# A change to a kernel

A Trainium2 kernel in Tile. Each change is traced through the code before it is run; then its result is given, and at the end why.

## The inputs

From the reference program:

~~~python
D_MODEL = 1024
BATCH = 1
SEQ = 512
DEPTH = 2
GRID_W = 64
HEAD_DIM = 64
A_HEADS = 8
A_KV_HEADS = 2
B_HEADS = 8
B_KV_HEADS = 2
C_HEADS = D_MODEL // HEAD_DIM
Q_BLOCK = 128
WINDOW = 128
NA_KH = 8
NA_KW = 16
MEM_TOKENS = 256
MEM_HEADS = 4
MEM_HEAD_DIM = D_MODEL // MEM_HEADS
D_FF = 256 * ((8 * D_MODEL // 3 + 255) // 256)
ROPE_THETA = 10000.0
LN_EPS = 1e-5
RMS_EPS = 1e-6
ALPHA = (2.0 * DEPTH) ** 0.25
BETA = (8.0 * DEPTH) ** -0.25
N_EVEN = (DEPTH + 1) // 2
N_ODD = DEPTH // 2
A_Q = A_HEADS * HEAD_DIM
A_KV = A_KV_HEADS * HEAD_DIM
B_Q = B_HEADS * HEAD_DIM
B_KV = B_KV_HEADS * HEAD_DIM
AB_IN = A_Q + 2 * A_KV + B_Q + 2 * B_KV
AB_OUT = (A_HEADS + B_HEADS) * HEAD_DIM
AB_SPLITS = [A_Q, A_Q + A_KV, A_Q + 2 * A_KV, A_Q + 2 * A_KV + B_Q, A_Q + 2 * A_KV + B_Q + B_KV]
C_WIDTH = C_HEADS * HEAD_DIM
kernel_name = "hybrid_axial_window_neighbourhood_encoder"
_drawn_inputs = setup_inputs
def setup_inputs(seed: int = 0) -> dict:
    key = jax.random.key(seed)
    ks = jax.random.split(key, 20)
    nrm = jax.random.normal
    f32 = jnp.float32
    d_sc = D_MODEL ** -0.5
    return {
        "x": nrm(ks[0], (BATCH, SEQ, D_MODEL), f32),
        "mem": nrm(ks[1], (BATCH, MEM_TOKENS, D_MODEL), f32),
        "ln_g": 1.0 + 0.02 * nrm(ks[2], (DEPTH, 4, D_MODEL), f32),
        "ln_b": 0.02 * nrm(ks[3], (DEPTH, 4, D_MODEL), f32),
        "ffn_w_gate": nrm(ks[4], (DEPTH, 2, D_MODEL, D_FF), f32) * d_sc,
        "ffn_w_up": nrm(ks[5], (DEPTH, 2, D_MODEL, D_FF), f32) * d_sc,
        "ffn_w_down": nrm(ks[6], (DEPTH, 2, D_FF, D_MODEL), f32) * (D_FF ** -0.5) * BETA,
        "ab_w_in": nrm(ks[7], (N_EVEN, D_MODEL, AB_IN), f32) * d_sc,
        "ab_w_out": nrm(ks[8], (N_EVEN, AB_OUT, D_MODEL), f32) * (AB_OUT ** -0.5) * BETA,
        "ab_q_gain": 1.0 + 0.02 * nrm(ks[9], (N_EVEN, HEAD_DIM), f32),
        "ab_k_gain": 1.0 + 0.02 * nrm(ks[10], (N_EVEN, HEAD_DIM), f32),
        "ab_sink": 0.5 * nrm(ks[11], (N_EVEN, B_HEADS), f32),
        "c_w_in": nrm(ks[12], (N_ODD, D_MODEL, 3 * C_WIDTH), f32) * d_sc,
        "c_w_out": nrm(ks[13], (N_ODD, C_WIDTH, D_MODEL), f32) * (C_WIDTH ** -0.5) * BETA,
        "c_rpb": 0.1 * nrm(ks[14], (N_ODD, C_HEADS, 2 * NA_KH - 1, 2 * NA_KW - 1), f32),
        "mem_w_q": nrm(ks[15], (DEPTH, D_MODEL, D_MODEL), f32) * d_sc,
        "mem_w_kv": nrm(ks[16], (DEPTH, D_MODEL, 2 * D_MODEL), f32) * d_sc,
        "mem_w_o": nrm(ks[17], (DEPTH, D_MODEL, D_MODEL), f32) * d_sc * BETA,
    }
def setup_inputs(seed=0):
    import zlib
    import numpy as np
    out = dict(_drawn_inputs(seed))
    spreads = {}
    factors = {'ab_q_gain': 8.0, 'ab_k_gain': 8.0, 'ab_sink': 8.0, 'c_rpb': 8.0}
    for name, (base, spread) in spreads.items():
        noise = np.random.default_rng([zlib.crc32(name.encode()), seed]).standard_normal(out[name].shape)
        drawn = base * np.exp(spread * noise) if base else spread * noise
        out[name] = __import__('jax').numpy.asarray(drawn.astype(out[name].dtype))
    for name, factor in factors.items():
        out[name] = (out[name] * factor).astype(out[name].dtype)
    return out
~~~

## The kernel

This version passes the check below. Parts that the changes do not touch are left out, as marked.

~~~python
import heapq
import math
from contextlib import ExitStack
import numpy as np
import concourse.bass as bass
import concourse.tile as tile
from concourse import mybir
from concourse._compat import with_exitstack
from concourse.masks import make_identity
F32 = mybir.dt.float32
F32R = mybir.dt.float32r
BF16 = mybir.dt.bfloat16
I32 = mybir.dt.int32
AF = mybir.ActivationFunctionType
ALU = mybir.AluOpType
AX = mybir.AxisListType
P = 128
ADDED = (2, 4)
D = 1024
S = 512
NT = S // P
KB = D // P
DFF = 2816
MEM = 256
GRID_W = 64
ROWS = S // GRID_W
ALPHA = 4.0 ** 0.25
LN_EPS = 1e-5
RMS_EPS = 1e-6
BIG = 1e30
C_BLOCKS = [(0, 24, 0), (8, 32, 1), (24, 32, 1), (40, 24, 2)]
BIAS_W = 32
BIAS_L, BIAS_R = 8, 8
class Op:
    __slots__ = ("engine", "ns", "call", "deps", "users", "wait", "ready", "end", "frees", "index", "rank", "dma")
class Space:
    def __init__(self, bufs):
        self.free = [0.0] * bufs
        self.queue = []
        self.next = 0
class Recorder:
    def __init__(self, graph, name):
        self.graph, self.name = graph, name
    def __getattr__(self, method):
        return lambda *args, **kw: self.graph.record(self.name, method, args, kw)
class Graph:
    LATENCY = {"tensor": 55.0, "vector": 36.0, "scalar": 36.0, "gpsimd": 85.0, "sync": 60.0}
    PATIENT = ("vector", "scalar")
    ENGINES = ("tensor", "vector", "scalar", "gpsimd", "sync")
    def __init__(self, tc):
        self.tc, self.nc = tc, tc.nc
        self.ops, self.spaces, self.tiles = [], {}, {}
        for e in self.ENGINES:
            setattr(self, e, Recorder(self, e))
        self.banks, self.after = None, None
    def tile(self, pool, shape, dtype, tag, name, bufs):
        space = self.spaces.setdefault(tag, Space(bufs))
        t = pool.tile(shape, dtype, tag=tag, name=name, bufs=bufs)
        key = t[:].tensor.name
        info = {"space": space, "users": set(), "log": [], "bank": pool is self.banks}
        self.tiles[key] = info
        space.queue.append(info)
        return t
    @staticmethod
    def extent(ap):
        dims = [list(d) for d in ap.ap]
        step = abs(dims[0][0]) or 1
        p0, lo = divmod(ap.offset, step)
        inner = [d for d in dims[1:] if d[1] > 1 and d[0] != 0]
        lo += sum(d[0] * (d[1] - 1) for d in inner if d[0] < 0)
        inner = sorted((abs(d[0]), d[1]) for d in inner)
        size = 1
        while inner and inner[0][0] <= size:
            size += inner[0][0] * (inner[0][1] - 1)
            inner.pop(0)
        runs = [lo]
        for stride, n in inner:
            runs = [r + stride * i for r in runs for i in range(n)]
        if len(runs) > 16:
            runs, size = [min(runs)], max(runs) + size - min(runs)
        return p0, p0 + dims[0][1], tuple((r, r + size) for r in sorted(runs))
    @staticmethod
    def cost(engine, method, out, ins, kw):
        n = 1
        for d in (out if method != "tensor_reduce" else ins[0]).ap[1:]:
            n *= d[1]
        wide = any(z.space == bass.MemoryType.PSUM for z in ins + [out]) if engine != "sync" else False
        if method == "dma_start":
            return max(n * out.ap[0][1] * 4 / 300.0, 600.0) if engine == "sync" else 600.0
        if engine == "tensor":
            return max((n + 32) / 2.4, 110)
        small = sum(1 for z in ins if z.ap[-1][1] == 1 and n > 1)
        if engine == "vector":
            if method in ("tensor_copy", "tensor_scalar") and not wide:
                n = n / 2
            return n / 0.96 + 152 + 60 * (small > 0) + 83 * ("accum_out" in kw)
        if engine == "scalar":
            return n / 1.2 + (165 if wide else 195) + 95 * small + 190 * ("accum_out" in kw)
        return n * {"tensor_scalar": 2.85, "memset": 0.9}.get(method, 2.2) + {"memset": 60}.get(method, 180)
    def record(self, engine, method, args, kw):
        kw = dict(kw)
        aps = [z for z in list(args) + list(kw.values()) if hasattr(z, "tensor")]
        outs = [kw[k] for k in ("out", "accum_out") if k in kw]
        if "out" not in kw:
            outs.insert(0, args[0])
# ... lines 106 to 113 left out
        if self.after and engine in self.after[1]:
            op.deps.add(self.after[0])
        for z, writes in [(z, False) for z in ins] + [(z, True) for z in outs]:
            info = self.tiles.get(z.tensor.name)
            if info is None:
                continue
            p0, p1, runs = self.extent(z)
            opens = writes and kw.get("start", False)
            keep = []
            for q, w, a0, a1, other in info["log"]:
# ... lines 124 to 135 left out
    def emit(self):
# ... lines 137 to 148 left out
        def release(op, t):
            op.ready = max(op.ready, t)
            op.wait -= 1
            if op.wait == 0:
                heapq.heappush(heaps[op.engine], (op.ready, op.rank, op.index, op))
        def grant(space):
            while space.next < len(space.queue) and space.free:
                info = space.queue[space.next]
                space.next += 1
                if info["users"]:
                    t = heapq.heappop(space.free)
                    for op in info["users"]:
                        release(op, t)
        def arrive(e):
            while heaps[e] and heaps[e][0][0] <= now[e]:
                _, rank, i, op = heapq.heappop(heaps[e])
                heapq.heappush(ready[e], (rank, i, op))
# ... lines 166 to 172 left out
        while done < len(self.ops):
# ... lines 174 to 199 left out
            now[e] = t + op.ns
            late = {"sync": 2600.0, "tensor": 165.0}.get(e, 5000.0 if op.dma else 0.0)
            end = now[e] + late
            done += 1
            for u in op.users:
                release(u, now[e] if e == u.engine and not op.dma else end + self.LATENCY[u.engine])
            touched = set()
            for info in op.frees:
                info["left"] -= 1
                info["at"] = max(info.get("at", 0.0), end)
                if info["left"] == 0:
                    heapq.heappush(info["space"].free, info["at"] + 60.0)
                    touched.add(info["space"])
            for space in touched:
                grant(space)
class Kernel:
    def __init__(self, ctx, tc, a, out):
        self.tc, self.a, self.out = tc, a, out
        self.nc = Graph(tc)
        pool = lambda name, bufs, **kw: ctx.enter_context(tc.tile_pool(name=name, bufs=bufs, **kw))
        self.cst = pool("cst", 1)
        self.big = pool("big", 1)
        self.t2p = pool("t2p", 1)
        self.slp = pool("slp", 1)
        self.sm = pool("sm", 8)
        self.psp = self.nc.banks = pool("psp", 8, space=bass.MemoryType.PSUM)
        self.dram = pool("dram", 1, space=bass.MemoryType.DRAM)
        self.n = 0
        self.keep = False
    def name(self, s):
        self.n += 1
        return f"{s}_{self.n}"
    BUFS = {"t2": 14, "slab": 31, "a": 3, "d": 2, "t": 3}
    def tile(self, pool, shape, dt, tag, bufs=None):
        return self.nc.tile(pool, shape, dt, tag, self.name(tag), bufs or self.BUFS.get(tag, 1))
    def t2(self, dt=F32R, shape=(P, 512)):
        return self.tile(self.t2p, list(shape), dt, "t2")
    def slab(self, dt=F32R, shape=(P, 1024)):
        return self.tile(self.slp, list(shape), dt, "slab")
    def pair(self):
        z = self.slab(F32R, (P, 2, 512))
        return z[:, 0, :], z[:, 1, :]
    def ps(self, tag):
        return self.tile(self.psp, [P, 512], F32, tag)
    def small(self, n, tag, bufs=8):
        return self.tile(self.sm, [P, n], F32, tag, bufs)
    def split(self, src, hi, lo, scale=None):
        nc = self.nc
        if scale is None:
            nc.scalar.copy(hi, src)
            nc.vector.tensor_tensor(out=lo, in0=src, in1=hi.bitcast(F32), op=ALU.subtract)
        else:
            nc.scalar.activation(hi, src, AF.Copy, scale=scale)
            nc.vector.scalar_tensor_tensor(
                out=lo, in0=src, scalar=scale, in1=hi.bitcast(F32), op0=ALU.mult, op1=ALU.subtract
            )
    def mm3(self, ps, st, mv, first, last, **kw):
        mm = self.nc.tensor.matmul
        mm(ps, st[0], mv[0], start=first, stop=False, **kw)
        mm(ps, st[0], mv[1], start=False, stop=False, **kw)
        mm(ps, st[1], mv[0], start=False, stop=last, **kw)
    def wide(self, raw, shape, added=False):
        nc = self.nc
        hi, lo = self.slab(F32R, (P, *shape)), self.slab(F32R, (P, *shape))
        nc.scalar.copy(hi, raw)
        if added:
            nc.scalar.activation(lo, raw, AF.Copy, scale=-1.0)
            nc.gpsimd.dma_start(out=lo, in_=raw, accum_op=ALU.add)
        else:
            nc.vector.tensor_tensor(out=lo, in0=raw, in1=hi.bitcast(F32), op=ALU.subtract)
        return hi, lo
    def weights(self, srcs, shape, added=False):
        raw = self.slab(F32, (P, *shape))
        for part, src in srcs:
            self.nc.sync.dma_start(out=part(raw), in_=src)
        return self.wide(raw, shape, added)
    def w_block(self, w, r0, nr, c0, nc_, added=False):
        src = w[r0 : r0 + nr * P, c0 : c0 + nc_].rearrange("(k p) f -> p k f", p=P)
        return self.weights([(lambda r: r, src)], (nr, nc_), added)
    def w_cols(self, w, c0, added=False):
        return [self.w_block(w, 512 * i, 4, c0, 256, added) for i in range(2)]
    def w_cols512(self, w, c0, added=False):
        return [self.w_block(w, 256 * i, 2, c0, 512, added) for i in range(4)]
    def w_rows(self, w, r0, c0=None, added=False):
        if c0 is not None:
            hi, lo = self.w_block(w, r0, 2, c0, 512, added)
            return [(hi[:, b], lo[:, b]) for b in range(2)]
        got = [self.w_block(w, r0 + P * b, 1, 0, D, added) for b in range(2)]
        return [(hi[:, 0], lo[:, 0]) for hi, lo in got]
    def w_rows_pairs(self, w, r0, c0=None, added=False):
        def block(b, n, cols):
            srcs = []
            for s in range(2):
                r = r0 + 256 * s + 64 * b
                srcs.append(
                    (lambda z, s=s: z[64 * s : 64 * s + 64], w[r : r + 64 * n, cols].rearrange("(b p) f -> p b f", p=64))
                )
            return self.weights(srcs, (n, cols.stop - cols.start), added)
        if c0 is None:
            return [(hi[:, 0], lo[:, 0]) for hi, lo in (block(b, 1, slice(0, D)) for b in range(2))]
        return block(0, 2, slice(c0, c0 + 512))
    def rsqrt(self, sums, n, tag, mean, eps):
        nc = self.nc
        y = self.small(n, tag + "y")
        nc.vector.tensor_scalar(y, sums, mean, eps, ALU.mult, ALU.add)
        nc.gpsimd.tensor_tensor(out=y, in0=y, in1=self.nhalf[:, :n], op=ALU.pow)
        return y
    def to_features(self, t):
# ... lines 308 to 310 left out
        for q in range(2):
# ... lines 312 to 317 left out
            if self.keep:
                if t % 2 == 0:
                    self.quarters[q, t // 2] = self.slab(F32, (P, 4, 256))
                nc.scalar.copy(self.quarters[q, t // 2][:, :, (t % 2) * P : (t % 2) * P + P], ps.rearrange("p (k n) -> p k n", k=4))
    def mix(self, dst, x, y, op, engine="vector"):
        getattr(self.nc, engine).tensor_tensor(out=dst, in0=x, in1=y, op=op)
        return dst
    def mixed_features(self):
        b, quarter = self.quarters, lambda: self.slab(F32, (P, 4, 256))
        t1 = self.mix(quarter(), b[0, 1], b[0, 0], ALU.subtract)
        t2 = self.mix(quarter(), b[1, 1], t1, ALU.subtract)
        part = lambda k, n: [z[:, 4 * k : 4 * k + 4, 256 * n : 256 * n + 256] for z in (self.xh, self.xl)]
        self.right = {1: part(0, 0), 2: part(1, 0), 3: part(1, 1)}
        self.right[6] = self.wide(t2, (4, 256))
        self.right[5] = self.wide(t1, (4, 256))
        t3 = self.mix(b[0, 1], b[1, 1], b[0, 1], ALU.subtract)
        self.right[7] = self.wide(t3, (4, 256))
        t4 = self.mix(b[1, 0], b[1, 0], t2, ALU.subtract)
        self.right[4] = part(0, 1)
        self.split(t4, *self.right[4])
    def xT(self, k, lo, hi):
        return self.xh[:, k, lo:hi], self.xl[:, k, lo:hi]
    def load_ln(self, i):
        got = []
        for name in ("ln_g", "ln_b"):
            z = self.slab(F32)
            self.nc.gpsimd.dma_start(out=z, in_=self.a[name][i : i + 1, :].broadcast_to([P, D]))
            got.append(z)
        return got
    def layer_norm(self, t, st, gb):
        nc = self.nc
        g, b = gb
        x = self.x[t]
        nmu = self.small(1, "nmu")
        nc.vector.tensor_scalar(nmu, st[:, 0:1], st[:, 1:2], -1.0 / D, ALU.add, ALU.mult)
        var = self.small(1, "var")
        nc.scalar.activation(self.junk, x, AF.Square, bias=nmu, scale=1.0, accum_out=var)
        y = self.slab(F32)
        nc.vector.scalar_tensor_tensor(out=y, in0=x, scalar=nmu, in1=g, op0=ALU.add, op1=ALU.mult)
        r = self.rsqrt(var, 1, "ln", 1.0 / D, LN_EPS / ALPHA**2)
        nc.vector.scalar_tensor_tensor(out=x, in0=y, scalar=r, in1=b, op0=ALU.mult, op1=ALU.add)
    def down_bank(self, acts, wts, t, h, coef, tag="d"):
        ps = self.ps(tag)
        for i, (act, w) in enumerate(zip(acts, wts)):
            self.mm3(ps, [z[:, t * P : (t + 1) * P] for z in act], w, i == 0, i == len(acts) - 1)
        v = self.x[t][:, h * 512 : (h + 1) * 512]
        self.nc.vector.scalar_tensor_tensor(out=v, in0=ps, scalar=coef, in1=v, op0=ALU.mult, op1=ALU.add)
    def down(self, acts, wts, coef, ln=None):
        nc = self.nc
        n = len(acts)
        for t in range(NT):
            st = self.small(2, "st") if ln else None
            for h in range(2):
                ps = self.ps("d")
                for i in range(n):
                    a = [z[:, t * P : (t + 1) * P] for z in acts[i]]
                    w = [z[:, h * 512 : (h + 1) * 512] for z in wts[i]]
                    self.mm3(ps, a, w, i == 0, i == n - 1)
                v = self.x[t][:, h * 512 : (h + 1) * 512]
                acc = {"accum_out": st[:, h : h + 1]} if ln else {}
                nc.vector.scalar_tensor_tensor(out=v, in0=ps, scalar=coef, in1=v, op0=ALU.mult, op1=ALU.add, **acc)
            if ln:
                self.layer_norm(t, st, ln["gb"])
                self.keep = ln["keep"]
                if ln["last"]:
                    dst = self.out.rearrange("(r c) d -> c r d", c=GRID_W)[16 * t : 16 * t + 16]
                    nc.sync.dma_start(out=dst, in_=self.x[t])
                else:
                    self.to_features(t)
    def project(self, w, b, ps, lo, hi):
        for k in range(KB):
            st = [z[:, k % 4, b * P : (b + 1) * P] for z in w[k // 4]]
            self.mm3(ps[:, lo:hi], st, self.xT(k, lo, hi), k == 0, k == KB - 1)
    def gated(self, pg, pu, n=512, dst=None):
        nc = self.nc
        sg = self.t2(F32)
        nc.scalar.activation(sg[:, :n], pg, AF.Silu)
        if dst is None:
            nc.vector.tensor_tensor(out=sg[:, :n], in0=pu, in1=sg[:, :n], op=ALU.mult)
        else:
            halves = lambda z: z[:, :n].rearrange("p (s n) -> p s n", s=2)
            nc.vector.tensor_tensor(out=dst, in0=halves(pu), in1=halves(sg), op=ALU.mult)
        return sg
# ... lines 401 to 429 left out
    def hidden(self, wg, wu, c0, dst):
        nc = self.nc
        w = {}
        for name, z, r in (("11", wg, 0), ("21", wu, 0), ("22", wu, 512), ("12", wg, 512)):
            w[name] = self.slab(F32, (P, 4, 256))
            nc.sync.dma_start(out=w[name], in_=z[r : r + 512, c0 : c0 + 256].rearrange("(k p) f -> p k f", p=P))
        shape, new = (4, 256), lambda: self.slab(F32, (P, 4, 256))
        left = {1: self.wide(w["11"], shape, 1 in ADDED)}
        s1 = self.mix(new(), w["21"], w["22"], ALU.add)
        left[2] = self.wide(w["12"], shape, 2 in ADDED)
        s2 = self.mix(new(), s1, w["11"], ALU.subtract)
        left[6] = self.wide(s2, shape, 6 in ADDED)
        left[5] = self.wide(s1, shape, 5 in ADDED)
        s3 = self.mix(w["21"], w["11"], w["21"], ALU.subtract)
        left[7] = self.wide(s3, shape, 7 in ADDED)
        s4 = self.mix(s2, w["12"], s2, ALU.subtract)
        left[3] = self.wide(s4, shape, 3 in ADDED)
        left[4] = self.wide(w["22"], shape, 4 in ADDED)
        def product(m, ps, first):
            for b in range(2):
                for k in range(4):
                    st = [z[:, k, b * P : (b + 1) * P] for z in left[m]]
                    mv = [z[:, k, :] for z in self.right[m]]
                    self.mm3(ps[:, b * 256 : b * 256 + 256], st, mv, first and b == k == 0, k == 3, skip_group_check=True)
        pa, pb, pc = self.ps("a"), self.ps("a"), self.ps("a")
        v, u, y = (self.t2(F32) for _ in range(3))
        flat = lambda z: z.rearrange("p b n -> p (b n)")
        product(1, pa, True)
# ... lines 458 to 474 left out
    def split_pair(self, z):
        hi, lo = self.pair()
        if len(z.shape) == 3:
            self.split(z, *(y.rearrange("p (s n) -> p s n", s=z.shape[1]) for y in (hi, lo)))
        else:
            self.split(z, hi, lo)
        return hi, lo
    def down_fast(self, h1, h2, w, r1, r2, coef, u2):
# ... lines 483 to 486 left out
        def mix(dst, x, y, op):
            nc.vector.tensor_tensor(out=dst, in0=x, in1=y, op=op)
            return dst
        bs = {}
        for name, r, c in (("11", r1, 0), ("12", r1, 512), ("22", r2, 512), ("21", r2, 0)):
            z = self.slab(F32, (P, 2, 512))
            nc.sync.dma_start(out=z, in_=w[r : r + 256, c : c + 512].rearrange("(b p) f -> p b f", p=P))
            bs[name] = z
        wide = lambda z: self.wide(z, (2, 512))
        left, right = {}, {}
        left[1] = self.split_pair(a11)
        right[1] = wide(bs["11"])
        t1 = mix(self.slab(F32, (P, 2, 512)), bs["12"], bs["11"], ALU.subtract)
        t2 = mix(self.slab(F32, (P, 2, 512)), bs["22"], t1, ALU.subtract)
        t3 = mix(bs["12"], bs["22"], bs["12"], ALU.subtract)
        s1 = mix(self.t2(F32), a21, a22, ALU.add)
        s2 = mix(self.t2(F32), s1, a11, ALU.subtract)
        left[6], right[6] = self.split_pair(s2), wide(t2)
        hh, hl = wide(h2.rearrange("p s b n -> p s (b n)"))
        left[2], left[4] = (hh[:, 0], hl[:, 0]), (hh[:, 1], hl[:, 1])
        right[2] = wide(bs["21"])
        t4 = mix(bs["21"], bs["21"], t2, ALU.subtract)
        left[5], right[5] = self.split_pair(s1), wide(t1)
        s3 = mix(self.t2(F32), a11, a21, ALU.subtract)
        left[7], right[7] = self.split_pair(s3), wide(t3)
        s4 = mix(self.t2(F32), a12, s2, ALU.subtract)
        left[3], right[3] = self.split_pair(s4), wide(bs["22"])
        right[4] = wide(t4)
# ... lines 515 to 517 left out
        if first:
            u2 = self.slab(F32, (P, 2, 512))
        into = {
            1: lambda b: u2[:, b], 6: lambda b: u2[:, b], 2: lambda b: x[b][:, n1], 5: lambda b: x[2 + b][:, n2],
# ... lines 522 to 524 left out
        for m, tag in ((1, "d"), (6, "t"), (2, 1), (5, "t"), (7, "d"), (3, 5), (4, 7)):
            for b in range(2):
# ... lines 527 to 533 left out
                if m == 1 and first:
                    nc.scalar.activation(v, ps, AF.Copy, scale=coef)
                else:
                    nc.vector.scalar_tensor_tensor(out=v, in0=ps, scalar=coef, in1=v, op0=ALU.mult, op1=ALU.add)
        return u2
    def ffn(self, i, ln_i, last, aside=None):
        nc = self.nc
        wg, wu, wd = (self.a[n][i] for n in ("ffn_w_gate", "ffn_w_up", "ffn_w_down"))
        coef, u2 = 0.5 / ALPHA, None
        for g in range(4):
            h1, h2 = (self.slab(F32, (P, 2, 2, 256)) for _ in range(2))
            if g == 0:
                self.ffn_by_tokens(wg, wu, i == 0, h1)
                self.mixed_features()
            else:
                self.hidden(wg, wu, 256 * g, h1)
            self.hidden(wg, wu, 1024 + 256 * g, h2)
            u2 = self.down_fast(h1, h2, wd, 256 * g, 1024 + 256 * g, coef, u2)
            if g == 0 and aside:
                nc.after = [op for op in nc.ops if op.dma][-1], {"sync"}
                aside()
                nc.after = None
        for t, h in ((0, 1), (2, 0), (2, 1), (1, 1), (3, 0), (3, 1)):
            v = self.x[t][:, h * 512 : (h + 1) * 512]
            nc.gpsimd.tensor_tensor(out=v, in0=v, in1=u2[:, t % 2], op=ALU.add)
        acts, ws = [], []
        for g in range(8, 11):
            both = self.hidden(wg, wu, 256 * g, self.slab(F32, (P, 2, 2, 256)))
            acts += [self.split_pair(both[:, :, b]) for b in range(2)]
            if g == 9:
                continue
            rows = [8] if g == 8 else [9, 10]
            gb = self.load_ln(ln_i) if g == 10 else None
            ws = [z for r in rows for z in self.w_rows(wd, 256 * r)]
            self.down(acts, ws, coef, {"gb": gb, "last": last, "keep": i == 1} if g == 10 else None)
            acts = []
    def transposed(self, parts):
        ps = self.ps("t")
        for lo, n, src in parts:
            self.nc.tensor.transpose(ps[:, lo : lo + n], src, self.ident[:n, :n])
        return ps
    def split_t2(self, ps, lo=0, hi=512, scale=None):
        h, l = self.pair()
        self.split(ps[:, lo:hi], h[:, lo:hi], l[:, lo:hi], scale)
        return h, l
    def normalise(self, u, r, on_vector):
        if on_vector and u.shape[1] > 256:
            return self.nc.vector.tensor_scalar(u, u, r, None, ALU.mult)
        engine = self.nc.vector if on_vector else self.nc.gpsimd
        engine.tensor_tensor(out=u, in0=u, in1=r.broadcast_to(list(u.shape)), op=ALU.mult)
    def softmax(self, u, rows, mn, lo, n, sums=None, on_vector=False):
        nc = self.nc
        l = self.small(1, "l")
        nc.scalar.activation(u[:rows, :n], sums if sums is not None else u[:rows, :n], AF.Exp, bias=mn[:rows], scale=-1.0, accum_out=l[:rows])
        nc.vector.reciprocal(l[:rows], l[:rows])
        self.normalise(u[:rows, lo:n], l[:rows], on_vector)
    def rope(self, src, n_heads, tab, t, dst):
# ... lines 591 to 593 left out
        c = cs[:, 0:1, :].broadcast_to([P, n_heads, 64])
        tmp = self.t2(F32)
        sv = src.rearrange("p (h d) -> p h d", d=64)
        tv = tmp[:, :w].rearrange("p (h d) -> p h d", d=64)
        for half in range(2):
# ... lines 599 to 601 left out
            )
        m = self.t2(F32)
        mv = m[:, :w].rearrange("p (h d) -> p h d", d=64)
        nc.vector.tensor_tensor(out=mv, in0=sv, in1=c, op=ALU.mult)
# ... lines 606 to 608 left out
    def rms(self, ps, n_heads):
        nc = self.nc
        w = n_heads * 64
        sq = self.t2(F32)
        nc.scalar.activation(sq[:, :w], ps, AF.Square)
        sums = self.small(8, "rh")[:, :n_heads]
        nc.vector.tensor_reduce(out=sums, in_=sq[:, :w].rearrange("p (h d) -> p h d", d=64), axis=AX.X, op=ALU.add)
        r = self.rsqrt(sums, n_heads, f"rms{n_heads}", 1.0 / 64, RMS_EPS)
# ... lines 617 to 623 left out
    def padded(self):
        tiles = [self.slab(F32R, (P, NT, 2, P)) for _ in range(2)]
        for z in tiles:
            self.nc.gpsimd.memset(z.bitcast(F32), 0.0)
        return tiles
    def mixer_ab(self, ln_i, last):
        nc, a = self.nc, self.a
        w_in, w_out = a["ab_w_in"], a["ab_w_out"]
        room = []
        def halves():
            if not room:
                z = self.slab(F32, (P, 2, 512))
                room.extend([z[:, 0, :], z[:, 1, :]])
            return room.pop(0)
        nc.after = [op for op in nc.ops if op.engine == "sync"][-1], {"sync"}
        tabs = {}
        for name, gain in (("q", "ab_q_gain"), ("k", "ab_k_gain"), ("b", None)):
            tab = halves()
            tab = tab.rearrange("p (t d) -> p t d", t=NT)
            src = a["rope_1d"] if gain is None else a["rope_2d"]
            for t in range(NT):
                nc.sync.dma_start(out=tab[:, t, :], in_=src.rearrange("(r c) d -> c r d", c=GRID_W)[16 * t : 16 * t + 16])
            if gain:
                gn = self.small(128, "gain", 1)
                nc.sync.dma_start(out=gn[:, 0:64], in_=a[gain][0:1, :].broadcast_to([P, 64]))
                for h in range(2):
                    nc.sync.dma_start(
                        out=gn[:, 64 + 32 * h : 96 + 32 * h],
                        in_=a[gain][0:1, 32 - 32 * h : 64 - 32 * h].broadcast_to([P, 32]),
                    )
                for t in range(NT):
                    nc.gpsimd.tensor_tensor(out=tab[:, t, :], in0=tab[:, t, :], in1=gn, op=ALU.mult)
            tabs[name] = tab
        nsink = self.small(8, "nsink", 1)
        nc.sync.dma_start(out=nsink, in_=a["ab_sink"][0:1, :].broadcast_to([P, 8]))
        nc.vector.tensor_scalar(nsink, nsink, -1.0, None, ALU.mult)
        nc.after = None
        def proj(ps, t, w, ks=range(KB)):
            for k in ks:
                st = self.xT(k, t * P, (t + 1) * P)
                mv = [z[:, k % 2, :] for z in w[k // 2]]
                self.mm3(ps, st, mv, k == 0, k == KB - 1)
            return ps
        def pairs(z, s=None):
            v = z.rearrange("p (pr s d) -> p s pr d", s=2, d=64)
            return v if s is None else v[:, s]
        def value(src, vp, t, n=1):
            dst = []
            for z in vp:
                v = z[:, t].rearrange("p v c -> p (v c)")
                dst.append(bass.AP(v.tensor, v.offset, [list(v.ap[0]), [256, n], [192, 2], [1, 64]]))
            self.split(src.rearrange("p (t v c) -> p t v c", t=n, v=2), *dst)
        def by_rows(z, natural):
            return z.rearrange("p (c r) -> p r c", r=ROWS) if natural else z
        def queries(tiles, pr, natural):
            ps = self.transposed([(t * P, P, tiles[t][:, pr * P : (pr + 1) * P]) for t in range(NT)])
            both = self.pair()
            for s, z in enumerate(both):
                own, other = slice(64 * s, 64 * s + 64), slice(64 - 64 * s, 128 - 64 * s)
                shape = lambda y: y.rearrange("p (r c) -> p r c", r=ROWS) if natural else y
                src = by_rows(ps[own], natural)
                nc.scalar.activation(shape(z[own]), src, AF.Copy, scale=-0.125)
                nc.vector.scalar_tensor_tensor(
                    out=shape(z[other]), in0=src, scalar=-0.125, in1=shape(z[own].bitcast(F32)), op0=ALU.mult, op1=ALU.subtract
                )
            return both
        def keys(tile_, natural):
            got = []
            for s in range(2):
                ps = self.transposed([(t * P, P, tile_[:, t, s].rearrange("p c d -> p (c d)")) for t in range(NT)])
                both = self.pair()
                shape = lambda y: y.rearrange("p (r c) -> p r c", r=ROWS) if natural else y
                self.split(by_rows(ps, natural), *(shape(z) for z in both))
                got.append(both)
            return got
        w0, w1 = self.w_cols512(w_in, 0), self.w_cols512(w_in, 512)
        qa, qb, va = [halves() for _ in range(NT)], [halves() for _ in range(NT)], self.padded()
        ka, kb = (self.slab(F32, (P, NT, 2, 2, 64)) for _ in range(2))
        for cg, t in ((0, 0), (0, 1), (0, 2), (1, 0), (0, 3), (1, 1), (1, 2), (1, 3)):
            ps = proj(self.ps("a"), t, w1 if cg else w0)
# ... lines 704 to 710 left out
        def scores(q, k, t, lo, n):
            ps = self.ps("a")
            for i in range(2):
                nc.tensor.matmul(ps[:, :n], q[:, t * P : (t + 1) * P], k[i][:, lo : lo + n], start=i == 0, stop=i == 1)
            return ps
        def weights_a(pr, s):
            if s == 0:
                q[0] = queries(qa, pr, False)
            p = {}
            for t in range(NT):
                ps = scores(q[0][s], kA[s], t, 0, S)
                mn = self.small(1, "mn")
                nc.vector.tensor_reduce(out=mn, in_=ps, axis=AX.X, op=ALU.min)
                u = self.t2(F32)
                self.softmax(u, P, mn, 0, S, sums=ps, on_vector=t == 0)
                for kk in range(NT):
                    p[t, kk] = u[:, kk * P : (kk + 1) * P]
            return p
        def weights_b(pr, s):
            if s == 0:
                q[0] = queries(qb, pr, True)
            p = {}
            for t in range(NT):
                b0, b1 = max(t - 1, 0), min(t + 2, NT)
                n = (b1 - b0) * P
                ps = scores(q[0][s], kB[s], t, b0 * P, n)
                u = self.t2(F32)
                head = nsink[:, s * 4 + pr : s * 4 + pr + 1]
                nc.gpsimd.tensor_copy(u[:, 0:1], head)
                mn = self.small(1, "mn")
                m0 = (b0 - t + 1) * P
                nc.vector.tensor_tensor_reduce(
                    out=u[:, 1 : 1 + n], in0=ps[:, :n], in1=self.band[:, m0 : m0 + n], scale=1.0, scalar=head,
                    op0=ALU.add, op1=ALU.min, accum_out=mn,
                )
                self.softmax(u, P, mn, 1, 1 + n)
                for kk in range(b0, b1):
                    p[t, kk] = u[:, 1 + (kk - b0) * P : 1 + (kk - b0 + 1) * P]
            return p
        def turned(p):
            got = []
            for kk in range(NT):
                ts = [t for t in range(NT) if (t, kk) in p]
                pt = self.transposed([(t * P, P, p[t, kk]) for t in ts])
                lo, hi = ts[0] * P, (ts[-1] + 1) * P
                got.append((lo, hi, [z[:, lo:hi] for z in self.split_t2(pt, lo, hi)]))
            return got
        def attend(po, s, pts, vp):
            for kk, (lo, hi, pt) in enumerate(pts):
                v = [z[:, kk, s, :] for z in vp]
                self.mm3(po[:, lo:hi], v, pt, s == 0 and kk == 0, s == 1 and kk == NT - 1, skip_group_check=True)
        w2 = self.w_cols512(w_in, 1024)
        vt, vt_, qb_ = self.t2(F32), [], {}
        def last_columns(t, half):
            if half == 0:
                qb_[t] = self.ps("d")
            ps = proj(qb_[t], t, w2, range(4 * half, 4 * half + 4))
            if half == 1:
                self.rope(ps[:, 0:256], 4, tabs["b"], t, pairs(qb[t], 1))
                self.rope(ps[:, 256:384], 2, tabs["b"], t, kb[:, t])
                nc.scalar.copy(vt[:, t * P : (t + 1) * P], ps[:, 384:512])
        def values_turned():
            ps = self.transposed([(t * P, P, vt[:, t * P : (t + 1) * P]) for t in range(NT)])
            vt_.append(self.t2(F32))
            nc.scalar.copy(vt_[0].rearrange("p (r c) -> p r c", r=ROWS), by_rows(ps, True))
        def values_b():
            value(self.transposed([(t * P, P, vt_[0][:, t * P : (t + 1) * P]) for t in range(NT)]), vb, 0, NT)
        def share(h, t):
            self.down_bank(acts[:4], [[z[:, b] for z in wa[h][b0]] for b0 in range(2) for b in range(2)], t, h, 1.0 / ALPHA)
        def half_rows(h):
            wa[h] = [self.w_rows_pairs(w_out, 128 * b, 512 * h) for b in range(2)]
# ... lines 782 to 797 left out
        for n, (f, v, pr, s) in enumerate(heads):
# ... lines 799 to 804 left out
            if s == 1:
                if n < 8:
                    acts.append(self.split_t2(po))
                else:
# ... lines 809 to 812 left out
                    acts.append((h, l))
            for g in aside.get(n, []):
                g()
        gb = self.load_ln(ln_i)
        ws = [z for b in range(2) for z in self.w_rows_pairs(w_out, 512 + 128 * b)]
        self.down(acts[4:], ws, 1.0 / ALPHA, {"gb": gb, "last": last, "keep": False})
    def bias_tables(self):
        g = self.a["rpb_g"]
        row = ROWS * (BIAS_L + BIAS_R + 31)
        self.bias = []
        for head in range(16):
            z = self.tile(self.dram, [P, BIAS_W * ROWS], F32, f"bias{head}")
            src = bass.AP(g.tensor, g.offset + head * ROWS * row + 15 * ROWS, [[row, ROWS], [-ROWS, 16], [1, BIAS_W * ROWS]])
            self.nc.sync.dma_start(out=z.rearrange("(c r) f -> r c f", r=ROWS), in_=src)
            self.bias.append(z)
    def mixer_c(self, ln_i, last):
        nc, a = self.nc, self.a
        w_in, w_out = a["c_w_in"], a["c_w_out"]
        ends = [self.slab(F32R, (P, KB, P)) for _ in range(2)]
        def values(grp, t):
            if t == 0:
                wv[0] = self.w_cols(w_in, 2 * D + 256 * grp)
                vp[grp] = [self.slab(F32R, (P, 2, 4, 2, 64)) for _ in range(2)]
                if grp == 0:
                    for dst, lo in ((slice(64, 128), 0), (slice(0, 64), 448)):
# ... lines 838 to 846 left out
        def queries(pair, first=False):
# ... lines 848 to 850 left out
            for lo, hi in [(0, 128), (128, 256), (256, 512)] if first else [(0, 512)]:
                self.project(wq[0], pair % 2, ps, lo, hi)
            parts = self.t2(), self.t2()
            self.split(ps, *parts, scale=-0.125)
            qs[pair] = self.pair()
            for s, z in enumerate(qs[pair]):
                for i, part in enumerate(parts):
                    nc.sync.dma_start(
                        out=z[64 * i : 64 * i + 64].bitcast(F32), in_=part[64 * s : 64 * s + 64].bitcast(F32)
                    )
        def keys(pair, first=False):
# ... lines 862 to 864 left out
            for lo, hi in [(0, 256), (256, 512)] if first else [(0, 512)]:
                self.project(wk[0], pair % 2, ps, lo, hi)
            parts = self.t2(), self.t2()
            self.split(ps, *parts)
            ks[pair] = [self.pair() for _ in range(2)]
            for s, both in enumerate(ks[pair]):
                for z, part in zip(both, parts):
                    for i in range(2):
                        nc.sync.dma_start(
                        out=z[64 * i : 64 * i + 64].bitcast(F32), in_=part[64 * s : 64 * s + 64].bitcast(F32)
                    )
        def biases(pair):
            table, inner = self.t2(F32), self.t2(F32)
            got = []
            for s in range(2):
                tab = table[:, s * 256 : s * 256 + 256]
                nc.gpsimd.dma_start(out=tab, in_=self.bias[2 * pair + s])
                outer = self.t2(F32)
                dst = [outer[:, 0:192], inner[:, s * 256 : s * 256 + 256], outer[:, 192:384]]
                for i, off in enumerate((64, 0, 0)):
# ... lines 885 to 893 left out
        def weights_of(pair):
            got = []
            for q, k, table in zip(qs.pop(pair), ks.pop(pair), biases(pair)):
                both = [self.t2(F32), self.t2(F32)]
                nc.gpsimd.memset(both[0][:, 0:64], 0.0)
                nc.gpsimd.memset(both[1][:, 448:512], 0.0)
                l = self.small(4, "l4")
                us = []
                for t, (kc, w, kind) in enumerate(C_BLOCKS):
# ... lines 903 to 921 left out
        def turned(us):
            pts = []
            for u in us:
                part = lambda t, j: u[t][:, j * P : (j + 1) * P]
                banks = [
                    [part(0, 1), part(1, 0), part(1, 1), part(2, 0)],
                    [part(2, 1), part(3, 0), part(0, 0), part(3, 1)],
                ]
                got = [self.split_t2(self.transposed([(i * P, P, z) for i, z in enumerate(bank)])) for bank in banks]
                pts.append(got)
            return pts
        def attend(pts, pair):
            pos = [self.ps("d") for _ in range(2)]
            for s, po in enumerate(pos):
                for j in range(4):
                    dst = po[:, j * P : j * P + 256] if j < 3 else po.rearrange("p (c n) -> p c n", c=4)[:, 0:4:3]
                    v = vp[pair // 2][j // 2][:, j % 2, 2 * (pair % 2) + s].rearrange("p z c -> p (z c)")
                    for i, z in enumerate(pts[s][j // 2]):
# ... lines 940 to 943 left out
                        )
            o = self.t2(F32)
            for s, po in enumerate(pos):
                y = o[64 * s : 64 * s + 64]
# ... lines 948 to 950 left out
        def share(n):
            h, t = divmod(n, 4)
            if t == 0:
                wo[h] = [z for r in range(2) for z in self.w_rows(w_out, 256 * r, 512 * h)]
            self.down_bank(acts[:4], wo[h], t, h, 1.0 / ALPHA, "a")
# ... lines 956 to 986 left out
    def memory_turned(self):
        raw = [self.slab(F32) for _ in range(2)]
        for m, z in enumerate(raw):
            self.nc.sync.dma_start(out=z, in_=self.a["mem"][m * P : (m + 1) * P])
        self.mt = []
        for kk in range(4):
            ps = self.transposed(
                [(j * 256 + m * P, P, raw[m][:, (2 * kk + j) * P : (2 * kk + j + 1) * P]) for j in range(2) for m in range(2)]
            )
            self.mt.append(self.split_t2(ps))
    def memory(self, i, ln_i, last):
# ... lines 998 to 1000 left out
        memT = lambda k, lo, hi: [z[:, (k % 2) * 256 + lo : (k % 2) * 256 + hi] for z in mt[k // 2]]
        def project(head):
            wk, wv = self.w_cols(w_kv, 256 * head), self.w_cols(w_kv, D + 256 * head)
            ps = self.ps("a")
            for b in range(2):
# ... lines 1006 to 1016 left out
            v = self.split_t2(ps)
            wq = self.w_cols(w_q, 256 * head)
            q = []
            for b in range(2):
                ps = self.ps("a")
                for lo, hi in [(0, 256), (256, 512)] if head == 0 else [(0, 512)]:
                    self.project(wq, b, ps, lo, hi)
                q.append(self.split_t2(ps, scale=-1.0 / 16))
            return kt, v, q
        def weights_of(kt, q):
            p = []
            for tt in range(2):
                ps = self.ps("a")
                for j in range(2):
                    t = 2 * tt + j
                    for b in range(2):
# ... lines 1033 to 1038 left out
                        )
                mn = self.small(2, "mn2")
                nc.vector.tensor_reduce(out=mn, in_=ps.rearrange("p (j m) -> p j m", j=2), axis=AX.X, op=ALU.min)
                u = self.t2(F32)
                for j in range(2):
                    c = slice(j * 256, j * 256 + 256)
# ... lines 1045 to 1050 left out
                pt = self.transposed(
                    [(t * P, P, p[t // 2][:, (t % 2) * 256 + kb * P : (t % 2) * 256 + (kb + 1) * P]) for t in range(NT)]
                )
                pts.append(self.split_t2(pt))
            got = []
            for db in range(2):
                po = self.ps("d")
                for kb in range(2):
                    c = kb * 256 + db * P
                    self.mm3(po, [z[:, c : c + P] for z in v], pts[kb], kb == 0, kb == 1)
                got.append(self.split_t2(po))
            return got
        acts = []
        kt, v, q = project(0)
        for head in range(4):
            p, now = weights_of(kt, q), v
            if head < 3:
                kt, v, q = project(head + 1)
            else:
                self.down(acts[:4], self.w_rows(w_o, 0) + self.w_rows(w_o, 256), 1.0 / ALPHA)
            acts += attend(p, now)
        gb = self.load_ln(ln_i)
        self.down(acts[4:], self.w_rows(w_o, 512) + self.w_rows(w_o, 768), 1.0 / ALPHA, {"gb": gb, "last": last, "keep": True})
    def load_x(self, t):
        src = self.a["x"].rearrange("(r c) d -> c r d", c=GRID_W)[16 * t : 16 * t + 16]
        self.nc.sync.dma_start(out=self.x[t], in_=src)
    def masks(self):
        self.band = self.tile(self.cst, [P, 384], F32, "band")
        self.nc.sync.dma_start(out=self.band, in_=self.a["band"])
        self.near = self.tile(self.cst, [P, 3, 32], F32, "near")
        self.nc.sync.dma_start(out=self.near, in_=self.a["near"])
    def run(self, phases=8):
        nc, a = self.nc, self.a
        self.ident = self.tile(self.cst, [P, P], F32, "ident")
        make_identity(self.tc.nc, self.ident)
        self.xh = self.tile(self.big, [P, KB, S], F32R, "xh")
        self.xl = self.tile(self.big, [P, KB, S], F32R, "xl")
        self.x = []
        for t in range(NT):
            self.x.append(self.tile(self.big, [P, D], F32, f"x{t}"))
        self.nhalf = self.tile(self.cst, [P, 8], F32, "nhalf")
        nc.gpsimd.memset(self.nhalf, -0.5)
        self.junk = self.tile(self.cst, [P, D], BF16, "junk")
        steps = [
            lambda last: self.ffn(0, 0, last, self.masks),
            lambda last: self.mixer_ab(1, last),
            lambda last: self.memory(0, 2, last),
            lambda last: self.ffn(1, 3, last, self.bias_tables),
            lambda last: self.ffn(2, 4, last),
            lambda last: self.mixer_c(5, last),
            lambda last: self.memory(1, 6, last),
            lambda last: self.ffn(3, 7, last),
        ]
        for i in range(phases):
            steps[i](i == phases - 1)
        nc.emit()
@with_exitstack
def tile_encoder(ctx: ExitStack, tc: tile.TileContext, a: dict, out: bass.AP, phases=8):
    Kernel(ctx, tc, a, out).run(phases)
def _rope(pos, dim):
    inv = np.float32(10000.0) ** (-np.arange(0, dim, 2, dtype=np.float32) / np.float32(dim))
    return pos[:, None] * inv[None, :]
def _table(ang):
    c, s = np.cos(ang.astype(np.float64)), np.sin(ang.astype(np.float64))
    return np.concatenate([c, c, -s, s], axis=1).astype(np.float32)
def _constants():
    n = np.arange(S)
    row, col = (n // GRID_W).astype(np.float32), (n % GRID_W).astype(np.float32)
    two = np.concatenate([_rope(row, 32), _rope(col, 32)], axis=1)
    q, k = np.arange(P)[:, None], np.arange(384)[None, :] - P
    band = np.where(np.abs(k - q) <= 128, 0.0, BIG).astype(np.float32)
    near = np.full((P, 3, 32), BIG, np.float32)
    for i, (qc, kc) in enumerate([(0, 0), (16, 8), (48, 40)]):
# ... lines 1124 to 1126 left out
        near[:, i, :] = np.where((key >= start[:, None]) & (key < start[:, None] + 16), 0.0, BIG)
    return {"rope_2d": _table(two), "rope_1d": _table(_rope(n.astype(np.float32), 64)), "band": band, "near": near}
def _layout(inputs):
    v = {k: np.ascontiguousarray(np.asarray(z)) for k, z in inputs.items()}
# ... lines 1131 to 1153 left out
def kernel(**inputs):
    import concourse.bacc as bacc
    from concourse.bass_utils import run_bass_kernel_spmd
    arrays = _layout(inputs)
    nc = bacc.Bacc("TRN2", target_bir_lowering=False, num_devices=1)
    a = {k: nc.dram_tensor(k, v.shape, mybir.dt.from_np(v.dtype), kind="ExternalInput").ap() for k, v in arrays.items()}
    out = nc.dram_tensor("out", (S, D), F32, kind="ExternalOutput").ap()
    with tile.TileContext(nc) as tc:
        tile_encoder(tc, a, out)
    r = run_bass_kernel_spmd(nc, [arrays], core_ids=[0])
    return r.results[0]["out"].reshape(1, S, D)
~~~

## The check

Each version is built for the chip and then run in the instruction-level simulator with its race detector on. The run must end, and the outputs must be finite and agree with the reference within bounds. A version can fail by a data race, a semaphore race, a deadlock, NaN or inf, wrong values, a read of memory that it has not written, or a refusal by the build. The simulator fills memory that was never written with NaN and refuses most reads of bytes that still belong to an earlier tile. Tile gives a tile its slot at its first write; tiles of one tag take their slots in the order in which the code first writes them, while other ready work may be reordered; a deadlock over slots is found when the kernel is built.

## Change 1, to the kernel above

~~~diff
--- before.py
+++ after.py
@@ -55,7 +55,7 @@
         self.banks, self.after = None, None
     def tile(self, pool, shape, dtype, tag, name, bufs):
         space = self.spaces.setdefault(tag, Space(bufs))
-        t = pool.tile(shape, dtype, tag=tag, name=name, bufs=bufs)
+        t = pool.tile(shape, dtype, tag=tag, name=name, bufs=min(bufs,{'t2':14,'slab':31,'a':3,'d':2,'t':3}.get(tag,bufs)))
         key = t[:].tensor.name
         info = {"space": space, "users": set(), "log": [], "bank": pool is self.banks}
         self.tiles[key] = info
@@ -229,7 +229,7 @@
     def name(self, s):
         self.n += 1
         return f"{s}_{self.n}"
-    BUFS = {"t2": 14, "slab": 31, "a": 3, "d": 2, "t": 3}
+    BUFS = {"t2": 14, "slab": 50, "a": 3, "d": 2, "t": 3}
     def tile(self, pool, shape, dt, tag, bufs=None):
         return self.nc.tile(pool, shape, dt, tag, self.name(tag), bufs or self.BUFS.get(tag, 1))
     def t2(self, dt=F32R, shape=(P, 512)):
~~~

### Trace

1. The diff, in order.
 - `Graph.tile`: `Space(bufs)` still takes the caller's count. `pool.tile` now takes `min(bufs, {...}.get(tag, bufs))`, capped at t2 14, slab 31, a 3, d 2, t 3.
 - `Kernel.BUFS`: the "slab" entry goes from 31 to 50.
 No semaphore, shape, PSUM bank or index is touched directly.

2. Values per tag. For "slab", `Space(50)` is built and the real pool gets min(50, 31) = 31. For t2 both sides get 14, and for a, d, t both get 3, 2, 3. Tags such as "bias0" and "mn" miss the dictionary, so `get(tag, bufs)` returns `bufs`. Only slab splits: 50 in the model, 31 in the machine.

3. Does SBUF overflow? A slab is at most 4096 bytes per partition: (P, 1024) fp32, (P, 2, 512), (P, NT, 2, P). The real pool keeps 31, so it stays 31 * 4096 = 126976 bytes. The other pools keep their sizes, so a space refusal is excluded.

4. Are new operands or bytes introduced? Every call, engine and access pattern is the same. Tile derives the dependencies from the accesses and generates the semaphores, so a changed recorded order does not remove a wait on a real tile. No unwritten read follows from the printed lines either.

5. What does the count 50 steer? `grant` runs `while space.next < len(space.queue) and space.free`, pops a slot and calls `release(op, t)` for every op in `info["users"]`. An op enters its heap only at `op.wait == 0`. At 31, the model hands out at most 31 slabs in creation order, and a recorded first write presumes no more than the machine has. At 50, ops of the 32nd to 50th slab become eligible while the first 31 are still held.

6. First trip. Slabs 0 to 49 are granted at time 0. A load needs only its destination, so sync can issue it long before compute that feeds off earlier slabs. `hidden` creates four raws, then 2 + 1 + 2 + 1 + 2 + 2 + 2 + 2 + 2 more: 20 slabs. A window of 50 therefore reaches the raws of later calls while conversions of an earlier call are unwritten. First-write order then differs from creation order, by more than 31 slots allow for.

7. Does that merely stall? Take a middle group, g = 1. `self.right` keeps 6 slabs for products 5, 6, 7, u2 keeps one, and raws of the two hidden calls and of `down_fast` add up to 12: 19 held. Twelve slots remain for left pairs. Left pairs return after their products, and raws return as they are consumed. This phase can plausibly drain, so no certain cycle is found here.

8. `mixer_ab` is tighter. Three tabs and eight qa/qb halves make 11 halves, thus 6 slabs. w0 and w1 each keep 4 hi/lo pairs, 16 slabs. `va` keeps 2, ka and kb 2. That sums to 26 long-lived slabs, with five left in the real pool for raws. Conversion of one w block needs a raw, a hi and a lo.

9. Can earlier work wait behind prefetch? With 50, the model has 24 slots beyond those 26. The four raws of w2 and further pairs fall inside the window. A raw written early holds its slot until its own hi and lo are written. If early raws and the 26 fill 31, the next first write needs a release; where that release needs a conversion, its hi is a later first write of the same tag. Tile keeps that first-write order, so reordering other ready work does not help. That would be a cycle over slots.

10. Does any line bound the run-ahead to 31? `nc.after` adds a dependency for sync ops only within the tables block and `aside`, and is then `None`. The selection loop of `emit` is partly left out, so the exact crossing point cannot be counted. `grant` is printed and knows only 50. The later phases, `mixer_c` and `memory`, add more raws among long-lived pairs under the same grant.

11. Weighing. Space, operand legality, races and values all close. The remaining fault is an order made for 50 slots replayed on 31, over eight phases, any one of which can close the cycle. The surplus may only stall, which leaves a chance of passing. The forecast is a slot deadlock found at build, most likely in a phase with many long-lived slabs.

Verdict before the run: it deadlocks (chance of passing: 17 in 100).

### Result

The version deadlocked.

~~~text
DeadlockException: Deadlock detected!
Tile slab_157_235 (needed by I-4552, InstDMACopy from kernel.py::112) is waiting for a slot of tag 'slab' of pool 'slp' (bufs=31); all of that tag's slots are held by slab_100_178, slab_103_181, slab_104_182, slab_105_183, slab_107_185, slab_108_186, slab_109_187, slab_111_189, slab_112_190, slab_113_191, slab_114_192, slab_116_194, slab_129_207, slab_130_208, slab_131_209, slab_132_210, slab_133_211, slab_136_214, slab_137_215, slab_147_225, slab_148_226, slab_155_233, slab_156_234, slab_53_131, slab_54_132, slab_55_133, slab_56_134, slab_57_135, slab_58_136, slab_88_166, slab_99_177.
Tile t_122_200 (needed by I-4576, InstMatmult from kernel.py::112) is waiting for a slot of tag 't' of pool 'psp' (bufs=3); all of that tag's slots are held by t_119_197, t_120_198, t_121_199.
If the tiles on a line above must be live at the same time, raise bufs= for their tag or give some of them another tag.
  line 1161, in kernel: with tile.TileContext(nc) as tc:
~~~

## Why change 1 failed

Another version passed the same check. Against the failing version (the hunks that bear on the fault; 7 others are left out):

~~~diff
--- before.py
+++ after.py
@@ -55,7 +55,7 @@
         self.banks, self.after = None, None
     def tile(self, pool, shape, dtype, tag, name, bufs):
         space = self.spaces.setdefault(tag, Space(bufs))
-        t = pool.tile(shape, dtype, tag=tag, name=name, bufs=min(bufs,{'t2':14,'slab':31,'a':3,'d':2,'t':3}.get(tag,bufs)))
+        t = pool.tile(shape, dtype, tag=tag, name=name, bufs=bufs)
         key = t[:].tensor.name
         info = {"space": space, "users": set(), "log": [], "bank": pool is self.banks}
         self.tiles[key] = info
@@ -229,7 +229,7 @@
     def name(self, s):
         self.n += 1
         return f"{s}_{self.n}"
-    BUFS = {"t2": 14, "slab": 50, "a": 3, "d": 2, "t": 3}
+    BUFS = {"t2": 8, "slab": 35, "u": 5, "d": 3}
     def tile(self, pool, shape, dt, tag, bufs=None):
         return self.nc.tile(pool, shape, dt, tag, self.name(tag), bufs or self.BUFS.get(tag, 1))
     def t2(self, dt=F32R, shape=(P, 512)):
~~~

The message reports `slab_157_235` waiting in a pool of `bufs=31` whose 31 slots are all held. The change made two counts disagree: `space = self.spaces.setdefault(tag, Space(bufs))` gets 50 through `"slab": 50`, while `pool.tile` gets `min(50, 31)` = 31. `grant` hands out slots while `space.free` is non-empty, so `emit` orders the instructions for 50 slabs and Tile must replay that order on 31.

Held `slab_53` to `slab_58` fit the hi/lo pairs in `self.right` for products 6, 5 and 7. The name counter places the stop in the first `ffn`: a group takes roughly 90 names or more, so 157 cannot lie beyond the first groups. `I-4552`, a DMA, is likely a raw weight load of the next group, issued while operands of unfinished products hold slots. Their release then likely stands behind that load in the replayed order. The wait of `I-4576` for tag `t` is likely a consequence: `t` has 3 slots on both sides.

The rule, that same-tag tiles are first written in code order and slot deadlocks are found at build, comes from the check; the message shows a slot deadlock found at the build, on the way out of `with tile.TileContext(nc) as tc:`.

The repair passes `bufs=bufs` and sets `"slab": 35`, so model and pool agree again. That removes the mismatch. The repair also changes the counts of other tags, and seven of its hunks are not shown. The passing kernel was protected by 31 on both sides.

On a chip. The build stops while the instructions are being ordered, so no program exists and nothing reaches a chip.

The trace in hindsight. Steps 2 and 5 decided it: 50 in `Space`, 31 in the pool.

Step 7 is false: "19 held. Twelve slots remain" leaves out `h1` and `h2`, two slabs per group. On its own terms that is 21 held and ten left. It also takes the group before as finished: by the name count, the held `slab_88` and the held names from `slab_99` to `slab_116` are likely operands and `u2` of group 0's `down_fast`. Its "This phase can plausibly drain" is refuted too, since name number 157 falls in the first `ffn`, long before `mixer_ab`.

Steps 8 and 9 therefore worked the wrong phase, though the sum of 26 there is right. Step 9's cycle is of the right kind but was not shown for the tiles in the message. The selection loop of `emit` is partly left out, as step 10 said; the result settles that nothing there limits the run-ahead to 31.

To carry over. When a kernel orders its own instructions with a model of slots, check that every tag has no more slots in the model than in the real pool. A clamp on only the real pool's side lets the order run ahead of the slots that exist.
